# A change to a kernel

A Trainium2 kernel in Tile for eight cores. Each change is traced through the code before it is run; then its result is given, and at the end why.

## The inputs

From the reference program:

~~~python
D_MODEL = 2048
BATCH = 1
SEQ = 256
DEPTH = 1
N_META = 16
HEAD_DIM = 64
MIX_WIDTH = D_MODEL
RWKV_WIDTH = MIX_WIDTH // 2
SB_WIDTH = MIX_WIDTH - RWKV_WIDTH
RWKV_HEADS = RWKV_WIDTH // HEAD_DIM
SB_HEADS = SB_WIDTH // HEAD_DIM
DECAY_LORA = 64
ICLR_LORA = 64
GATE_LORA = 160
RWKV_COLS = 3 * RWKV_WIDTH + DECAY_LORA + ICLR_LORA + GATE_LORA
SB_COLS = 3 * SB_WIDTH
IN_COLS = RWKV_COLS + SB_COLS
D_FF = ((8 * D_MODEL // 3 + 255) // 256) * 256
CONV_WIDTH = 3
SB_BLOCK = 128
DEEPNORM_ALPHA = (2.0 * DEPTH) ** 0.25
DEEPNORM_BETA = (8.0 * DEPTH) ** -0.25
LN_EPS = 1e-5
GN_EPS = 64e-5
RMS_EPS = 1e-6
kernel_name = "hymba_rwkv7_stickbreak_deepnorm_convffn"
_first_inputs = setup_float32
_narrow_inputs = setup_float32
~~~

## The kernel

This version passes the check below. Parts that the changes do not touch are left out, as marked.

~~~python
import math
import ml_dtypes
import numpy as np
import concourse.bass as bass
import concourse.tile as tile
from concourse import mybir
AF = mybir.ActivationFunctionType
OP = mybir.AluOpType
BF = mybir.dt.bfloat16
F32 = mybir.dt.float32
GR = [list(range(8))]
T = 272
# ... lines 13 to 15 left out
LAM = math.exp(-0.5)
CH = [(0, 96), (96, 192), (192, 272)]
# ... lines 18 to 28 left out
class _Consts:
    def __init__(self):
        self.cols, self.off, self.n = [], {}, 0
    def add(self, name, a):
        b = np.zeros((128, a.shape[1]), np.float32)
        b[: a.shape[0]] = a
        self.off[name] = (self.n, a.shape[1])
        self.cols.append(b)
        self.n += a.shape[1]
    def table(self):
        return np.concatenate(self.cols, axis=1)
def _consts():
    i = np.arange(128)
    c = _Consts()
    blk = (i[:, None] // 64 == i[None, :] // 64).astype(np.float32)
    c.add("blk", blk)
    c.add("cen", np.eye(128) - blk / 64)
    c.add("blk64", blk / 64)
    c.add("ntri", -(i[:, None] >= i[None, :]).astype(np.float32))
    c.add("nones", -np.ones((128, 128)))
# ... lines 49 to 58 stand in the diff
    for p in range(128):
        for t in range(2):
            sel[p, t * 32 + 2 * (p % 16) + t] = 1
    c.add("sel", sel)
    f = _Consts()
    f.add("avg8", (i[:, None] // 8 == i[None, :] // 8) / 8.0)
    f.add("avg4", (i[:, None] % 32 == i[None, :] % 32) / 4.0)
    f.add("ones", np.ones((128, 128)))
    return c, f
def kernel(tc, ins, outs):
    _kernel(tc, ins, outs)
def _kernel(tc, ins, outs, dbg=None):
    nc = tc.nc
    V, S, G, P = nc.vector, nc.scalar, nc.gpsimd, nc.tensor
    out = outs[0]
    cb, cf = _consts()
    tab = nc.inline_tensor(cb.table().astype(ml_dtypes.bfloat16), name="ctab")
    tabf = nc.inline_tensor(cf.table().astype(np.float32), name="ftab")
    with tc.sbuf_pool(name="sb", bufs=1) as pool, tc.psum_pool(name="ps", bufs=1) as pp, tc.manual_schedule():
        def sb(name, shape, dt=BF, tag=None, bufs=None):
# ... lines 79 to 86 stand in the diff
        pid = nc.sync.partition_id()
        pidv = nc.vector.partition_id()
        pidg = nc.gpsimd.partition_id()
        X01 = sb("X01", [128, 2, 2048], tag="xf", bufs=1)
        x0, x1 = X01[:, 0, :], X01[:, 1, :]
        nc.sync.dma_start(out=x0, in_=ins["x"][0, 0:128, :])
        nc.sync.dma_start(out=x1, in_=ins["x"][0, 128:256, :])
        xm = sb("xm", [128, 256])
        rA, rB, rC, rD = sb("rA", [32, 128]), sb("rB", [32, 128]), sb("rC", [64, 128]), sb("rD", [32, 128])
        nc.scalar.dma_start(out=xm[:], in_=ins["meta_tokens"][:, :].rearrange("t (c f) -> (t c) f", f=256))
        nc.scalar.dma_start(out=rA[0:16, :], in_=ins["emb_ln_g"][:].rearrange("(k p) -> k p", p=128))
        nc.scalar.dma_start(out=rA[16:32, :], in_=ins["emb_ln_b"][:].rearrange("(k p) -> k p", p=128))
        CF = sb("cf", [128, cf.n], F32)
        nc.scalar.dma_start(out=CF[:], in_=tabf[:, :])
        S.preload_act_table_set("natural_log_exp_and_others")
        w_in = ins["w_in"][0]
        wl = sb("wl", [128, 16, 288], tag="wl", bufs=1)
        nc.sync.dma_start(out=wl[:], in_=w_in[:, 3072:3360].rearrange("(k p) n -> p k n", p=128))
        W = {}
        Wall = sb("Wall", [128, 6, 16, 128], tag="big", bufs=1)
        CB = sb("cb", [128, cb.n])
# ... lines 108 to 114 stand in the diff
        G.memset(ident, 1.0)
        G.affine_select(ident, ident, [[1, 128]], OP.is_equal, 0.0, base=0, channel_multiplier=-1)
        V.memset(rB[:], 0.0)
        V.memset(rC[:], 0.0)
        V.memset(rD[:], 0.0)
        eps = sb("eps", [128, 4], F32)
        V.memset(eps[:, 0:1], 1e-5)
        V.memset(eps[:, 1:2], 64e-5)
        V.memset(eps[:, 2:3], 1e-6)
        V.memset(eps[:, 3:4], 8 * math.log(2.0))
        mu = ins["rwkv_mu"]
        w2a2 = sb("w2a2", [128, 128])
        G.dma_start(out=rB[0:3, :], in_=mu[0, 0:3072].rearrange("(k c) -> k c", c=1024)[:, bass.ds(pidg * 128, 128)])
        G.dma_start(out=rB[3:5, :], in_=mu[0, 3072:3328].rearrange("(k p) -> k p", p=128))
        for r, n in ((5, "rwkv_w0"), (6, "rwkv_a0"), (7, "rwkv_k_k"), (8, "rwkv_k_a")):
            G.dma_start(out=rB[r:r + 1, :], in_=ins[n][0:1, :])
        G.dma_start(out=w2a2[0:64, :], in_=ins["rwkv_w2"][0])
        G.dma_start(out=w2a2[64:128, :], in_=ins["rwkv_a2"][0])
        nc.sync.dma_start(out=CB[:], in_=tab[:, :])
        G.memset(Wall[0:1, 0, 0, 0:1], 0.0)
# ... lines 135 to 137 left out
        loadw("sq", 3360)
        loadw("sk", 4384)
        loadw("sv", 5408)
        nc.sync.dma_start(out=rD[0:1, :], in_=ins["rwkv_r_k"][0:1, :, :].rearrange("a h d -> a (h d)"))
        for r, n in ((1, "rwkv_gn_g"), (2, "rwkv_gn_b"), (3, "sb_norm_g")):
            nc.sync.dma_start(out=rD[r:r + 1, :], in_=ins[n][0:1, :])
        nc.sync.dma_start(out=rD[4:5, 0:32], in_=mu[0:1, 3328:3360])
# ... lines 145 to 154 left out
        nc.sync.dma_start(out=rC[0:16, :], in_=ins["ln1_g"][0, :].rearrange("(k p) -> k p", p=128))
        nc.sync.dma_start(out=rC[16:32, :], in_=ins["ln1_b"][0, :].rearrange("(k p) -> k p", p=128))
        for i in range(3):
            nc.sync.dma_start(out=rC[32 + 6 * i: 37 + 6 * i, :], in_=ins["ffn_conv_w"][0, i, 0:640].rearrange("(k p) -> k p", p=128))
            nc.sync.dma_start(out=rC[37 + 6 * i: 38 + 6 * i, 0:64], in_=ins["ffn_conv_w"][0, i:i + 1, 640:704])
        nc.sync.dma_start(out=rC[50:55, :], in_=ins["ffn_conv_b"][0, 0:640].rearrange("(k p) -> k p", p=128))
        nc.sync.dma_start(out=rC[55:56, 0:64], in_=ins["ffn_conv_b"][0:1, 640:704])
        nc.sync.dma_start(out=rC[56:58, :], in_=ins["ln1_g"][0, bass.ds(pid * 256, 256)].rearrange("(k p) -> k p", p=128))
        st = sb("st", [128, 9, 6], F32)
        mv = sb("mv", [128, 3, 2], F32)
        rstd = sb("rstd", [128, 3], F32)
        nmr = sb("nmr", [128, 3], F32)
        def rs_nm(i):
            S.activation(rstd[:, i:i + 1], mv[:, i, 1:2], AF.Ln, bias=eps[:, 0:1])
            S.activation(rstd[:, i:i + 1], rstd[:, i:i + 1], AF.Exp, scale=-0.5)
        def nrm(i, ap):
# ... lines 171 to 180 stand in the diff
            V.bn_stats(st[:, c, :], x0[:, 512 * c:512 * c + 512])
        V.bn_aggr(mv[:, 0, :], st[:, 0:4, :])
        rs_nm(0)
        junk = hT[:].rearrange("p k t -> p (k t)")[:, 0:1024]
        ac = sb("ac", [128, 2], F32)
        S.activation(junk, x1[:, 1024:2048], AF.Identity, scale=1.0 / 2048, accum_out=ac[:, 0:1])
        S.activation(junk, x1[:, 1024:2048], AF.Square, scale=2048.0 ** -0.5, accum_out=ac[:, 1:2])
        for c in range(2):
            V.bn_stats(st[:, 4 + c, :], x1[:, 512 * c:512 * c + 512])
        V.bn_aggr(mv[:, 1, :], st[:, 4:6, :])
        V.bn_stats(st[:, 8, :], xm[:])
        V.bn_aggr(mv[:, 2, :], st[:, 8:9, :])
# ... lines 193 to 201 stand in the diff
        V.scalar_tensor_tensor(e1[:, 0:1], mv[:, 1, 0:1], mv[:, 1, 0:1], mv[:, 1, 1:2], OP.mult, OP.add)
        V.scalar_tensor_tensor(mv[:, 1, 0:1], mv[:, 1, 0:1], 0.5, ac[:, 0:1], OP.mult, OP.add)
        V.scalar_tensor_tensor(e1[:, 1:2], e1[:, 0:1], 0.5, ac[:, 1:2], OP.mult, OP.add)
# ... lines 205 to 215 stand in the diff
        V.tensor_tensor(mm2[:], mv[:, 2, 0:1], mv[:, 2, 0:1], OP.mult)
        V.tensor_tensor(mv[:, 2, 1:2], mp[:, 1:2], mm2[:], OP.subtract)
        rs_nm(2)
        S.preload_act_table_set("sigmoid_and_others")
        nrm(1, x1)
# ... lines 221 to 515 stand in the diff
                else:
# ... lines 517 to 524 stand in the diff
        pc = ps()
        P.matmul(pc[:, 0:T], lhsT=C("cen"), rhs=yb[:], start=True, stop=True)
        ysq = sb("ysq", [128, T])
        S.activation(ysq[:], pc[:, 0:T], AF.Square)
        pv = ps()
        P.matmul(pv[:, 0:T], lhsT=C("blk64"), rhs=ysq[:], start=True, stop=True)
        grs = sb("grs", [128, T], F32, "q2", 1)
        S.activation(grs[:], pv[:, 0:T], AF.Ln, bias=eps[:, 1:2])
        S.activation(grs[:], grs[:], AF.Exp, scale=-0.5)
        gt = sb("gt", [128, T], F32, "q3", 1)
        V.scalar_tensor_tensor(gt[:], pc[:, 0:T], colD[:, 1:2], grs[:], OP.mult, OP.mult)
        V.scalar_tensor_tensor(gt[:], gt[:], colD[:, 2:3], bon[:], OP.add, OP.add)
        V.tensor_tensor(yrw[:], gt[:, T0:T], gg[:, T0:T], OP.mult)
        dump("yrw", yrw[:])
        ES = sb("ES", [128, 2, 8, N1], tag="es", bufs=1)
        esb, erw = ES[:, 0], ES[:, 1]
        def allgather(dst, src, pat="R p f -> S p R f"):
            with tc.collective(replica_groups=GR, shared_outs=[dst], sems=1) as cc:
                (r,) = cc.sems
                inc = cc.remote_dma_broadcast_einops(dst, src, remote_sem=r, repeat=pat)
# ... lines 545 to 551 left out
        wd = sb("wd", [128, 6, 2048], tag="big", bufs=1)
# ... lines 553 to 555 left out
        for n in ("ln1_g", "ln1_b", "ln2_g", "ln2_b"):
            bc[n] = sb("bc_" + n, [128, 512])
            for g in range(4):
                nc.sync.dma_start(out=bc[n][32 * g:32 * g + 32, :], in_=ins[n][0:1, 512 * g:512 * g + 512].broadcast_to([32, 512]))
        U = sb("U", [128, 8, 2, N1 + 2], tag="wl", bufs=1)
        V.tensor_copy(U[:, :, :, N1:N1 + 1], colC[:, 0:16].rearrange("p (r m) -> p r m", m=2).unsqueeze(3))
        V.tensor_copy(U[:, :, :, N1 + 1:N1 + 2], colC[:, 16:32].rearrange("p (r m) -> p r m", m=2).unsqueeze(3))
        ub, uq, ug = sb("ub", [128, 2, N1]), sb("uq", [128, 2, N1]), sb("ug", [128, 2, N1])
        hown = sb("hown", [128, 2, N1])
        V.tensor_copy(hown[:], hT[:, bass.ds(pidv * 2, 2), T0:T])
        for m in range(2):
            a = ps()
            for k in list(range(8, 16)) + list(range(8)):
                src = erw[:, k, :] if k < 8 else esb[:, k - 8, :]
                P.matmul(a[:, 0:N1], lhsT=wo[:, k, 128 * m:128 * m + 128], rhs=src, start=k == 8, stop=k == 7)
            V.scalar_tensor_tensor(ub[:, m, :], hown[:, m, :], ALPHA, a[:, 0:N1], OP.mult, OP.add)
            S.activation(uq[:, m, :], ub[:, m, :], AF.Square)
            V.tensor_scalar(ug[:, m, :], ub[:, m, :], colC[:, 56 + m:57 + m], None, OP.mult)
# ... lines 574 to 576 left out
        for i, t in enumerate((ub, uq)):
# ... lines 578 to 580 left out
            S.copy(strow[:, i * N1:(i + 1) * N1], a[0:1, 0:N1])
# ... lines 582 to 587 left out
        mean, rs1, mr1 = sb("mean", [128, T], F32, "q5", 1)[:, 0:N1], sb("rs1", [128, T], F32, "q6", 1)[:, 0:N1], sb("mr1", [128, T], F32, "q7", 1)[:, 0:N1]
        S.mul(mean[:], p1[:, 0:N1], 1.0 / 2048)
        S.activation(mr1[:], mean[:], AF.Square)
        V.scalar_tensor_tensor(rs1[:], p2[:, 0:N1], 1.0 / 2048, mr1[:], OP.mult, OP.subtract)
        V.tensor_scalar(rs1[:], rs1[:], 0.0, 1e-5, OP.max, OP.add)
        S.activation(rs1[:], rs1[:], AF.Ln)
        S.activation(rs1[:], rs1[:], AF.Exp, scale=-0.5)
# ... lines 595 to 601 left out
        pr = ps()
        for z in range(2):
            P.matmul(pr[:, z:z + 1], lhsT=ro[:, z].rearrange("p g t -> p (g t)"), rhs=Cf("ones")[0:1, 0:1], start=True, stop=True)
        rsc = sb("rsc", [128, 2], F32)
        V.tensor_copy(rsc[:, 0:1], pr[:, 0:1])
        V.tensor_scalar(rsc[:, 1:2], pr[:, 1:2], -ALPHA, None, OP.mult)
        pr = ps()
        for g in range(4):
            for j in range(4):
                P.matmul(pr[32 * g:32 * g + 32, 128 * j:128 * j + 128], lhsT=uo[:, 4 * g + j, :], rhs=ident, start=True, stop=True)
        res = sb("res", [128, 512], F32)
        V.tensor_scalar(res[:], pr[:], rsc[:, 0:1], ALPHA, OP.mult, OP.mult)
# ... lines 614 to 617 left out
        cw = lambda i, t: colC[:, 32 + 6 * i + t: 33 + 6 * i + t]
        V.tensor_tensor(wsum[:], colC[:, 32:38], colC[:, 38:44], OP.add)
        V.tensor_tensor(wsum[:], wsum[:], colC[:, 44:50], OP.add)
        act = sb("act", [128, 6, 256])
        Uk = U[:].rearrange("p r m f -> p (r m) f")
        def up(lo):
            a = ps()
            for k in range(16):
                P.matmul(a[:, 0:N1 + 2], lhsT=wu[:, k, lo:lo + 128], rhs=Uk[:, k, :], start=k == 0, stop=k == 15)
            return a
        for t in (5, 0, 1, 2, 3, 4):
# ... lines 629 to 631 left out
            go, vo = slice(0, n), (slice(64, 128) if t == 5 else slice(0, 128))
            cc_ = sb("cc%d" % t, [128, 4], F32)
            V.tensor_scalar(cc_[0:n, 0:1], pg_[go, N1:N1 + 1], -1.0, None, OP.mult)
            V.scalar_tensor_tensor(cc_[0:n, 1:2], pg_[go, N1 + 1:N1 + 2], wsum[0:n, t:t + 1], colC[0:n, 50 + t:51 + t], OP.mult, OP.add)
            V.tensor_scalar(cc_[0:n, 2:3], pv_[vo, N1:N1 + 1], -1.0, None, OP.mult)
            V.tensor_copy(cc_[0:n, 3:4], pv_[vo, N1 + 1:N1 + 2])
            gt_ = sb("gt%d" % t, [128, N1], F32, "fgt", 2)
            V.tensor_tensor(gt_[0:n], pg_[go, 0:N1], rs1[0:n], OP.mult)
            V.scalar_tensor_tensor(gt_[0:n], mr1[0:n], cc_[0:n, 0:1], gt_[0:n], OP.mult, OP.add)
            sv_ = sb("sv%d" % t, [128, 256], F32, "fsv", 2)
            S.activation(sv_[0:n], gt_[0:n, 0:256], AF.Copy, scale=cw(0, t)[0:n])
            V.scalar_tensor_tensor(sv_[0:n], gt_[0:n, 1:257], cw(1, t)[0:n], sv_[0:n], OP.mult, OP.add)
            V.scalar_tensor_tensor(sv_[0:n], gt_[0:n, 2:258], cw(2, t)[0:n], sv_[0:n], OP.mult, OP.add)
            sl_ = sb("sl%d" % t, [128, 256], F32, "fsl", 2)
            S.activation(sl_[0:n], sv_[0:n], AF.Silu, bias=cc_[0:n, 1:2])
            vt_ = sb("vt%d" % t, [128, 256], F32, "fvt", 2)
# ... lines 648 to 655 left out
        sel = C("sel").rearrange("p (t m) -> p t m", t=2)
        PA = sb("PA", [128, 4, 2, 512], tag="hT", bufs=1)
        RE = sb("RE", [128, 4, 2, 512], tag="es", bufs=1)
        for j in range(4):
            part, recv = PA[:, j], RE[:, j]
            for t in range(2):
                a = ps()
                for i, k in enumerate((5, 0, 1, 2, 3, 4)):
                    n = 64 if k == 5 else 128
                    P.matmul(a[:], lhsT=av[0:n, k, t], rhs=wv[0:n, k, j], start=i == 0, stop=i == 5)
                (V.tensor_copy if t else S.copy)(part[:, t, :], a[:])
            with tc.collective(replica_groups=GR, shared_outs=[recv], sems=1) as cc:
                (r,) = cc.sems
                inc = cc.remote_dma_broadcast_einops(recv, part, remote_sem=r, rearrange="R (S i) t c -> S (R i) t c", sizes={"S": 8, "i": 16})
# ... lines 670 to 683 left out
        V.scalar_tensor_tensor(f4[:, 2:3], f4[:, 0:1], f4[:, 0:1], f4[:, 1:2], OP.mult, OP.subtract)
# ... lines 685 to 696 left out
~~~

## The check

Each version is built for the chip and then run in the instruction-level simulator with its race detector on. The run must end, and the outputs must be finite and agree with the reference within bounds. A version can fail by a data race, a semaphore race, a deadlock, NaN or inf, wrong values, a read of memory that it has not written, or a refusal by the build. The simulator fills memory that was never written with NaN and refuses most reads of bytes that still belong to an earlier tile. Tile gives a tile its slot at its first write; tiles of one tag take their slots in the order in which the code first writes them, while other ready work may be reordered; a deadlock over slots is found when the kernel is built.

## Change 1, to the kernel above

~~~diff
--- before.py
+++ after.py
@@ -49,10 +49,13 @@
     s = np.arange(96)
     su = (s[:, None] < s[None, :]).astype(np.float32)
     iu = (s[:, None] <= s[None, :]).astype(np.float32)
-    c.add("m4", np.concatenate([-su, iu, su, iu], axis=1))
     off = lambda m: ((s[:, None] // (2 * m) == s[None, :] // (2 * m)) & (s[:, None] // m % 2 == 1) & (s[None, :] // m % 2 == 0)).astype(np.float32)
-    c.add("nm1", -off(1))
-    c.add("m1t", off(1).T)
+    c.add("m2", np.concatenate([-(su + np.eye(96)), -(off(1) + np.eye(96))], axis=1))
+    c.add("m3", np.concatenate([iu, su, iu], axis=1))
+    c.add("lv1t", off(1).T + np.eye(96))
+    p = np.arange(128)
+    e1 = np.concatenate([(s[None, :] == p[:, None] % 64), (s[None, :] == 64 + p[:, None] % 64)], axis=1).astype(np.float32)
+    c.add("em", np.concatenate([e1, -e1], axis=1))
     for m in (2, 4, 8, 16, 32, 64):
         c.add("lv%d" % m, off(m) + np.eye(96))
     sel = np.zeros((128, 64))
@@ -79,8 +82,8 @@
             if tag is None:
                 return pool.tile(shape, dt, name=name)
             return pool.tile(shape, dt, name=name, tag=tag, bufs=bufs)
-        def ps(shape=(128, 512), dt=F32, tag="ps", bufs=4):
-            return pp.tile(list(shape), dt, name=tag, tag=tag, bufs=bufs)
+        def ps(shape=(128, 512), dt=F32, tag="ps"):
+            return pp.tile(list(shape), dt, name=tag, tag=tag, bufs={"ps": 4, "pz": 3, "pj": 1}[tag])
         def dump(name, ap):
             if dbg is not None and name in dbg:
                 nc.sync.dma_start(out=dbg[name][:], in_=ap)
@@ -108,7 +111,7 @@
         def loadw(n, o):
             W[n] = Wall[:, len(W)]
             nc.sync.dma_start(out=W[n], in_=w_in[:, bass.ds(pid * 128 + o, 128)].rearrange("(k p) n -> p k n", p=128))
-        C = lambda n: CB[:, cb.off[n][0]: cb.off[n][0] + cb.off[n][1]]
+        C = lambda n: CB[0:96 if n[0] in "ml" else 128, cb.off[n][0]: cb.off[n][0] + cb.off[n][1]]
         Cf = lambda n: CF[:, cf.off[n][0]: cf.off[n][0] + cf.off[n][1]]
         idt = sb("idt", [128, 128])
         ident = idt[:]
@@ -171,10 +174,16 @@
             V.scalar_tensor_tensor(nmr[:, i:i + 1], mv[:, i, 0:1], -1.0, rstd[:, i:i + 1], OP.mult, OP.mult)
             V.tensor_scalar(ap, ap, rstd[:, i:i + 1], nmr[:, i:i + 1], OP.mult, OP.add)
         hT = sb("hT", [128, 16, T], tag="hT", bufs=1)
+        TP = 288
         cs = sb("cs", [128, 290], F32)
+        sg = sb("sg", [128, TP], F32)
+        km, rm = sb("km", [128, TP], F32), sb("rm", [128, TP], F32)
+        rn, aa = sb("rn", [128, TP], F32, "q1", 1), sb("aa", [128, TP], F32)
+        vm = sb("vm", [128, TP])
+        for t_ in (sg, km, rm, rn, aa, vm):
+            G.memset(t_[:, T:TP], 0.0)
         V.memset(cs[:, 0:1], 0.0)
-        V.memset(cs[:, T + 1:290], 0.0)
-        wm = ps(tag="pz", bufs=2)
+        wm = ps(tag="pj")
         for i in range(12):
             P.matmul(wm[:], lhsT=ident, rhs=x0[:, 512 * (i % 4):512 * (i % 4) + 512], start=True, stop=True)
         for c in range(4):
@@ -193,9 +202,9 @@
         me = sb("me", [128, 2], F32)
         V.tensor_copy(me[:, 0:1], mv[:, 2, 0:1])
         V.scalar_tensor_tensor(me[:, 1:2], mv[:, 2, 0:1], mv[:, 2, 0:1], mv[:, 2, 1:2], OP.mult, OP.add)
-        mp = ps(tag="pz", bufs=2)
+        mp = ps(tag="pj")
         P.matmul(mp[:, 0:2], lhsT=Cf("avg8"), rhs=me[:], start=True, stop=True)
-        rp = ps([128, 1024], BF, "pz", 2)
+        rp = ps([128, 1024], BF, "pz")
         P.transpose(rp[:, 0:32], rA[:], ident[0:32, 0:32])
         nrm(0, x0)
         e1 = sb("e1", [128, 2], F32)
@@ -205,11 +214,12 @@
         V.scalar_tensor_tensor(e1[:, 0:1], mv[:, 1, 0:1], mv[:, 1, 0:1], e1[:, 1:2], OP.mult, OP.subtract)
         V.tensor_scalar(mv[:, 1, 1:2], e1[:, 0:1], -1.0, 0.0, OP.mult, OP.max)
         rs_nm(1)
+        KT = ((0, 3), (3, 6), (6, 9), (9, 13), (13, 16))
         pts = []
-        for k4 in range(4):
-            pt = ps([128, 4, 256], BF, "ps", 4)
-            for kk in range(4):
-                P.transpose(pt[:, kk, 0:128], x0[:, 512 * k4 + 128 * kk:512 * k4 + 128 * kk + 128], ident)
+        for i, (k0, k1) in enumerate(KT):
+            pt = ps([128, 4, 256], BF, "ps" if i < 4 else "pz")
+            for k in range(k0, k1):
+                P.transpose(pt[:, k - k0, 0:128], x0[:, 128 * k:128 * k + 128], ident)
             pts.append(pt)
         mm2 = sb("mm2", [128, 1], F32)
         V.tensor_copy(mv[:, 2, 0:1], mp[:, 0:1])
@@ -221,295 +231,338 @@
         colA = sb("colA", [128, 32], F32)
         V.tensor_copy(colA[:], rp[:, 0:32])
         nrm(2, xm[:])
-        pm = ps([128, 1024], BF, "pz", 2)
+        pm = ps([128, 1024], BF, "pz")
         for h in range(2):
             P.transpose(pm[:, 128 * h:128 * h + 128], xm[:, 128 * h:128 * h + 128], ident)
         hm = sb("hm", [128, 2, 8, 16], F32)
         gv = colA[:, 0:16].rearrange("p (c h) -> p h c", h=2)
         bv = colA[:, 16:32].rearrange("p (c h) -> p h c", h=2)
-        for k4 in range(4):
-            pt = pts[k4]
-            for kk in range(4):
-                k = 4 * k4 + kk
-                P.transpose(pt[:, kk, 128:256], x1[:, 128 * k:128 * k + 128], ident)
-            for kk in range(4):
-                k = 4 * k4 + kk
-                if k % 2 == 0 or k == 15:
-                    V.tensor_scalar(hT[:, k, 16:T], pt[:, kk, :], colA[:, k:k + 1], colA[:, 16 + k:17 + k], OP.mult, OP.add)
+        for h in range(2):
+            V.tensor_tensor(hm[:, h], pm[:, 128 * h:128 * h + 128].rearrange("p (t c) -> p c t", c=8), gv[:, h, :].unsqueeze(2).broadcast_to([128, 8, 16]), OP.mult)
+            G.tensor_tensor(hT[:, h::2, 0:16], hm[:, h], bv[:, h, :].unsqueeze(2).broadcast_to([128, 8, 16]), OP.add)
+        for i, (k0, k1) in enumerate(KT):
+            pt = pts[i]
+            for k in range(k0, k1):
+                P.transpose(pt[:, k - k0, 128:256], x1[:, 128 * k:128 * k + 128], ident)
+        for i, (k0, k1) in enumerate(KT):
+            pt = pts[i]
+            for k in range(k0, k1):
+                if i % 2 == 0:
+                    V.tensor_scalar(hT[:, k, 16:T], pt[:, k - k0, :], colA[:, k:k + 1], colA[:, 16 + k:17 + k], OP.mult, OP.add)
                 else:
-                    S.activation(hT[:, k, 16:T], pt[:, kk, :], AF.Identity, bias=colA[:, 16 + k:17 + k], scale=colA[:, k:k + 1])
-            if k4 == 1:
-                for h in range(2):
-                    V.tensor_tensor(hm[:, h], pm[:, 128 * h:128 * h + 128].rearrange("p (t c) -> p c t", c=8), gv[:, h, :].unsqueeze(2).broadcast_to([128, 8, 16]), OP.mult)
-                    G.tensor_tensor(hT[:, h::2, 0:16], hm[:, h], bv[:, h, :].unsqueeze(2).broadcast_to([128, 8, 16]), OP.add)
+                    S.activation(hT[:, k, 16:T], pt[:, k - k0, :], AF.Identity, bias=colA[:, 16 + k:17 + k], scale=colA[:, k:k + 1])
         dump("hT", hT[:])
-        rp2 = ps([128, 1024], BF, "pz", 2)
+        rp2 = ps([128, 1024], BF, "pj")
         P.transpose(rp2[:, 0:32], rB[:], ident[0:32, 0:32])
         colB = sb("colB", [128, 32], F32)
         V.tensor_copy(colB[:], rp2[:, 0:32])
         omm = sb("omm", [128, 8], F32)
         V.tensor_scalar(omm[:, 0:5], colB[:, 0:5], -1.0, 1.0, OP.mult, OP.add)
         V.tensor_scalar(omm[:, 6:7], colB[:, 8:9], -1.0, 1.0, OP.mult, OP.add)
-        def projg(a, w, lo, n):
-            for k in range(16):
+        colD = sb("colD", [128, 32], F32)
+        colC = sb("colC", [128, 64], F32)
+        def proj(a, w, lo, n, ks=range(16)):
+            for k in ks:
                 P.matmul(a[0:n, 0:T], lhsT=w[:, k, lo:lo + n], rhs=hT[:, k, :], start=k == 0, stop=k == 15)
-                if k % 4 == 3:
-                    yield
-        def proj(w, lo, n):
-            a = ps()
-            for _ in projg(a, w, lo, n):
-                pass
             return a
-        colD = sb("colD", [128, 32], F32)
-        def mix(a, i, n, name):
-            t = sb(name, [128, T], F32, {"l1": "q1", "l2": "q2", "l3": "q3"}.get(name), 1)
+        def mixa(t, a, i, n, eng):
+            if eng == "act":
+                S.activation(t[0:n, 0:T], a[0:n, 0:T], AF.Identity, scale=omm[0:n, i:i + 1])
+            else:
+                V.tensor_scalar(t[0:n, 0:T], a[0:n, 0:T], omm[0:n, i:i + 1], None, OP.mult)
+        def mixb(t, a, i, n, o=None):
+            o = t if o is None else o
             m = colB[0:n, i:i + 1] if i < 5 else colD[0:n, 4:5]
-            S.activation(t[0:n, :], a[0:n, 0:T], AF.Identity, scale=omm[0:n, i:i + 1])
-            V.scalar_tensor_tensor(t[0:n, 1:T], a[0:n, 0:T - 1], m, t[0:n, 1:T], OP.mult, OP.add)
-            return t
+            V.scalar_tensor_tensor(o[0:n, 1:T], a[0:n, 0:T - 1], m, t[0:n, 1:T], OP.mult, OP.add)
         yrw = sb("yrw", [128, N1])
         ysb = sb("ysb", [128, N1])
         gg = sb("gg", [128, T])
-        colC = sb("colC", [128, 64], F32)
-        ST = [(0, 128), (128, 256), (256, 272)]
-        def side():
-            a = ps([128, 1024], BF, "pz", 2)
-            P.transpose(a[:, 0:32], rD[:], ident[0:32, 0:32])
-            V.tensor_copy(colD[:], a[:, 0:32])
-            V.tensor_scalar(omm[:, 5:6], colD[:, 4:5], -1.0, 1.0, OP.mult, OP.add)
-            qT, kT = sb("qT", [128, T]), sb("kT", [128, T])
-            a = ps(tag="pz", bufs=2)
-            yield from projg(a, W["sq"], 0, 128)
-            S.mul(qT[:], a[:, 0:T], 0.125)
-            a = ps(tag="pz", bufs=2)
-            yield from projg(a, W["sk"], 0, 128)
-            S.copy(kT[:], a[:, 0:T])
-            vt = sb("vt", [128, 3, 128])
-            for i, (s0, s1) in enumerate(ST):
-                a = ps(tag="pz", bufs=2)
-                for k in range(16):
-                    P.matmul(a[0:s1 - s0, 0:128], lhsT=hT[:, k, s0:s1], rhs=W["sv"][:, k, :], start=k == 0, stop=k == 15)
-                    if k % 8 == 7:
-                        yield
-                S.copy(vt[0:s1 - s0, i, :], a[0:s1 - s0, 0:128])
-            lg = sb("lg", [128, 2, T])
-            for j, (lo, n) in enumerate(((128, 128), (256, 32))):
-                a = ps(tag="pz", bufs=2)
-                yield from projg(a, wl, lo, n)
-                t = mix(a, 4 + j, n, "l%d" % (2 + j))
-                G.tensor_scalar(t[0:n], t[0:n], -1.0, 40.0, OP.mult, OP.min)
-                yield
-                S.activation(t[0:n], t[0:n], AF.Exp)
-                S.activation(t[0:n], t[0:n], AF.Ln, bias=1.0)
-                S.activation(lg[0:n, j, :], t[0:n], AF.Exp, scale=-1.0)
-                yield
-            a = ps(tag="pz", bufs=2)
+        qT, kT = sb("qT", [128, T]), sb("kT", [128, T])
+        vt = sb("vt", [128, 3, 128])
+        lg = sb("lg", [128, 2, T])
+        VK = (0, 128, 144)
+        def projs():
+            yield
+            a = ps(tag="pj")
+            for j in range(0, 16, 4):
+                proj(a, wl, 128, 128, range(j, j + 4))
+                yield
+            t = sb("l2", [128, T], F32, "l2", 1)
+            mixa(t, a, 4, 128, "act")
+            mixb(t, a, 4, 128)
+            yield
+            G.tensor_scalar(t[:], t[:], -1.0, 40.0, OP.mult, OP.min)
+            a = ps(tag="pj")
+            for j in range(0, 16, 4):
+                proj(a, wl, 256, 32, range(j, j + 4))
+                yield
+                if j == 0:
+                    S.activation(t[:], t[:], AF.Exp)
+                if j == 4:
+                    S.activation(t[:], t[:], AF.Ln, bias=1.0)
+                if j == 8:
+                    S.activation(lg[:, 0, :], t[:], AF.Exp, scale=-1.0)
+            t = sb("l3", [32, T], F32, "l3", 1)
+            mixa(t, a, 5, 32, "act")
+            mixb(t, a, 5, 32)
+            yield
+            G.tensor_scalar(t[:], t[:], -1.0, 40.0, OP.mult, OP.min)
+            for i in range(3):
+                a = ps(tag="pj")
+                for j in range(0, 16, 8):
+                    for k in range(j, j + 8):
+                        P.matmul(a[:, 0:128], lhsT=hT[:, k, VK[i]:VK[i] + 128], rhs=W["sv"][:, k, :], start=k == 0, stop=k == 15)
+                    yield
+                S.copy(vt[:, i, :], a[:, 0:128])
+                if i == 0:
+                    S.activation(t[:], t[:], AF.Exp)
+                if i == 1:
+                    S.activation(t[:], t[:], AF.Ln, bias=1.0)
+                if i == 2:
+                    S.activation(lg[0:32, 1, :], t[:], AF.Exp, scale=-1.0)
+            a = ps([128, 1024], BF, "pj")
+            P.transpose(a[:, 0:64], rC[:], ident[0:64, 0:64])
+            yield
+            S.copy(colC[:], a[:, 0:64])
+            a = ps(tag="pj")
             P.matmul(a[:, 0:T], lhsT=g2[:, 0, :], rhs=lg[:, 0, :], start=True, stop=False)
             P.matmul(a[:, 0:T], lhsT=g2[0:32, 1, :], rhs=lg[0:32, 1, :], start=False, stop=True)
+            yield
             S.copy(gg[:], a[:, 0:T])
-            a = ps([128, 1024], BF, "pz", 2)
-            P.transpose(a[:, 0:64], rC[:], ident[0:64, 0:64])
-            S.copy(colC[:], a[:, 0:64])
-            yield
-            po = ps(tag="po", bufs=1)
-            for h in range(2):
-                d = slice(64 * h, 64 * h + 64)
-                SP = []
-                for i, (s0, s1) in enumerate(ST):
-                    m, n = s1 - s0, T - s0
-                    z = ps(tag="pz", bufs=2)
-                    P.matmul(z[0:m, 0:n], lhsT=kT[d, s0:s1], rhs=qT[d, s0:T], start=True, stop=True)
-                    e = sb("e%d%d" % (h, i), [128, T], F32, "e", 2)
-                    S.activation(e[0:m, 0:n], z[0:m, 0:n], AF.Abs)
-                    S.activation(e[0:m, 0:n], e[0:m, 0:n], AF.Exp, scale=-1.0)
-                    S.activation(e[0:m, 0:n], e[0:m, 0:n], AF.Ln, bias=1.0)
-                    sp = sb("sp%d%d" % (h, i), [128, T])
-                    V.scalar_tensor_tensor(sp[0:m, 0:n], z[0:m, 0:n], 0.0, e[0:m, 0:n], OP.max, OP.add)
-                    G.affine_select(sp[0:m, 0:m], sp[0:m, 0:m], [[1, m]], OP.is_gt, 0.0, base=0, channel_multiplier=-1)
-                    SP.append(sp)
-                    yield
-                AT = []
-                for i, (s0, s1) in enumerate(ST):
-                    m, n = s1 - s0, T - s0
-                    z = ps(tag="pz", bufs=2)
-                    P.matmul(z[0:m, 0:n], lhsT=kT[d, s0:s1], rhs=qT[d, s0:T], start=True, stop=False)
-                    P.matmul(z[0:m, 0:n], lhsT=C("ntri")[0:m, 0:m], rhs=SP[i][0:m, 0:n], start=False, stop=i == 2)
-                    for j in range(i + 1, 3):
-                        j0, j1 = ST[j]
-                        P.matmul(z[0:m, j0 - s0:n], lhsT=C("nones")[0:j1 - j0, 0:m], rhs=SP[j][0:j1 - j0, 0:T - j0], start=False, stop=j == 2)
-                    at = sb("at%d%d" % (h, i), [128, T], BF, "at", 3)
-                    S.activation(at[0:m, 0:n], z[0:m, 0:n], AF.Exp)
-                    G.affine_select(at[0:m, 0:m], at[0:m, 0:m], [[1, m]], OP.is_gt, 0.0, base=0, channel_multiplier=-1)
-                    AT.append(at)
-                    yield
-                for i, (s0, s1) in enumerate(ST):
-                    m, n = s1 - s0, T - s0
-                    P.matmul(po[d, s0:T], lhsT=vt[0:m, i, d], rhs=AT[i][0:m, 0:n], start=i == 0, stop=i == 2)
+        def attn():
+            HD = (slice(0, 64), slice(64, 128))
+            z, e, s0, A0 = [], [], [], []
+            W1 = T + 160
+            def scores(d, st):
+                a = ps(tag="pz")
+                P.matmul(a[:, 0:T], lhsT=kT[d, 0:128], rhs=qT[d, :], start=True, stop=False)
+                P.matmul(a[:, T:T + 144], lhsT=kT[d, 128:256], rhs=qT[d, 128:T], start=False, stop=False)
+                P.matmul(a[:, T + 144:W1], lhsT=kT[d, 144:272], rhs=qT[d, 256:T], start=False, stop=st)
+                return a
+            def mask(t):
+                for o in (0, T):
+                    G.affine_select(t[:, o:o + 128], t[:, o:o + 128], [[1, 128]], OP.is_gt, 0.0, base=0, channel_multiplier=-1)
+                l = t[:, T + 144:W1]
+                G.affine_select(l, l, [[1, 16]], OP.is_gt, 0.0, base=112, channel_multiplier=-1)
+                G.affine_select(l, l, [[0, 16]], OP.is_ge, 0.0, base=-112, channel_multiplier=1)
+            for h in range(2):
+                z.append(scores(HD[h], True))
+                e.append(sb("e%d" % h, [128, W1], F32, "fgt", 2))
+                s0.append(sb("s0%d" % h, [128, W1], BF, "fsv", 2))
+                A0.append(sb("a0%d" % h, [128, W1], BF, "fsl", 2))
+            yield
+            for h in range(2):
+                V.tensor_scalar(e[h][:], z[h][:, 0:W1], 40.0, None, OP.min)
+                yield
+            for h in range(2):
+                S.activation(e[h][:], e[h][:], AF.Exp)
+                yield
+                S.activation(e[h][:], e[h][:], AF.Ln, bias=1.0)
+                yield
+            for h in range(2):
+                V.tensor_tensor(s0[h][:], z[h][:, 0:W1], e[h][:], OP.max)
+                yield
+                mask(s0[h])
+            yield
+            Z = []
+            for h in range(2):
+                a = scores(HD[h], False)
+                s1, s2 = s0[h][:, T:T + 144], s0[h][:, T + 144:W1]
+                P.matmul(a[:, 0:T], lhsT=C("ntri"), rhs=s0[h][:, 0:T], start=False, stop=False)
+                P.matmul(a[:, 128:T], lhsT=C("nones"), rhs=s1, start=False, stop=False)
+                P.matmul(a[:, 256:T], lhsT=C("nones"), rhs=s2, start=False, stop=False)
+                P.matmul(a[:, T:W1], lhsT=C("ntri"), rhs=s0[h][:, T:W1], start=False, stop=False)
+                P.matmul(a[:, T + 128:T + 144], lhsT=C("nones"), rhs=s2, start=False, stop=True)
+                Z.append(a)
+                yield
+            for h in range(2):
+                S.activation(A0[h][:], Z[h][:, 0:W1], AF.Exp)
+                yield
+                mask(A0[h])
+            yield
+            po = ps(tag="pz")
+            for h in range(2):
+                d = HD[h]
+                P.matmul(po[d, 0:T], lhsT=vt[:, 0, d], rhs=A0[h][:, 0:T], start=True, stop=False)
+                P.matmul(po[d, 128:T], lhsT=vt[:, 1, d], rhs=A0[h][:, T:T + 144], start=False, stop=False)
+                P.matmul(po[d, 256:T], lhsT=vt[:, 2, d], rhs=A0[h][:, T + 144:W1], start=False, stop=True)
                 yield
             osq = sb("osq", [128, T])
             S.activation(osq[:], po[:, 0:T], AF.Square)
             yield
-            pv = ps(tag="pz", bufs=2)
+            pv = ps(tag="pz")
             P.matmul(pv[:, 0:T], lhsT=C("blk64"), rhs=osq[:], start=True, stop=True)
+            yield
             ors = sb("ors", [128, T], F32)
             S.activation(ors[:], pv[:, 0:T], AF.Ln, bias=eps[:, 2:3])
             S.activation(ors[:], ors[:], AF.Exp, scale=-0.5)
+            yield
             V.scalar_tensor_tensor(ysb[:], po[:, T0:T], colD[:, 3:4], ors[:, T0:T], OP.mult, OP.mult)
             dump("ysb", ysb[:])
-        sg_ = side()
-        def pump(n=1):
-            for _ in range(n):
-                next(sg_, None)
-        l1 = mix(proj(wl, 0, 128), 3, 128, "l1")
+        sproj, sattn = projs(), attn()
+        def pump(which="ab"):
+            if "a" in which:
+                next(sproj, None)
+            if "b" in which:
+                next(sattn, None)
+        l1 = sb("l1", [128, T], F32, "q2", 1)
+        a1 = proj(ps(), wl, 0, 128)
+        mixa(l1, a1, 3, 128, "act")
+        mixb(l1, a1, 3, 128)
         la = sb("la", [128, T])
         S.activation(la[0:64, :], l1[0:64, :], AF.Tanh)
-        V.tensor_copy(la[64:128, :], l1[64:128, :])
-        ak = proj(W["k"], 0, 128)
-        km = mix(ak, 1, 128, "km")
+        G.tensor_copy(la[64:128, :], l1[64:128, :])
+        ak = proj(ps(), W["k"], 0, 128)
+        px = ps(tag="pz")
+        P.matmul(px[:, 0:T], lhsT=w2a2[0:64, :], rhs=la[0:64, :], start=True, stop=True)
+        S.activation(sg[:, 0:T], px[:, 0:T], AF.Sigmoid, bias=colB[:, 5:6])
+        pa = ps(tag="pz")
+        P.matmul(pa[:, 0:T], lhsT=w2a2[64:128, :], rhs=la[64:128, :], start=True, stop=True)
+        S.activation(aa[:, 0:T], pa[:, 0:T], AF.Sigmoid, bias=colB[:, 6:7])
+        mixa(km, ak, 1, 128, "dve")
+        mixb(km, ak, 1, 128)
         ksq = sb("ksq", [128, T])
-        S.activation(ksq[:], km[:], AF.Square, scale=colB[:, 7:8])
-        px = ps()
-        P.matmul(px[:, 0:T], lhsT=w2a2[0:64, :], rhs=la[0:64, :], start=True, stop=True)
-        sg = sb("sg", [128, T], F32)
-        S.activation(sg[:], px[:, 0:T], AF.Sigmoid, bias=colB[:, 5:6])
-        pa = ps()
-        P.matmul(pa[:, 0:T], lhsT=w2a2[64:128, :], rhs=la[64:128, :], start=True, stop=True)
-        aa = sb("aa", [128, T], F32)
-        S.activation(aa[:], pa[:, 0:T], AF.Sigmoid, bias=colB[:, 6:7])
+        S.activation(ksq[:], km[:, 0:T], AF.Square, scale=colB[:, 7:8])
         S.preload_act_table_set("natural_log_exp_and_others")
-        NC = 3
-        V.tensor_tensor_scan(cs[:, 1:T + 1], sg[:], sg[:], 0.0, OP.add, OP.bypass)
-        mid = sb("mid", [128, 4], F32)
-        for c, (a, b) in enumerate(CH):
-            V.tensor_copy(mid[:, c:c + 1], cs[:, (a + b) // 2:(a + b) // 2 + 1])
-        csm = sb("csm", [128, 2, 288], F32)
-        mb = mid[:, 0:3].unsqueeze(2).broadcast_to([128, 3, 96])
-        V.tensor_tensor(csm[:, 1, :].rearrange("p (c t) -> p c t", c=3), cs[:, 1:289].rearrange("p (c t) -> p c t", c=3), mb, OP.subtract)
-        V.tensor_tensor(csm[:, 0, :].rearrange("p (c t) -> p c t", c=3), cs[:, 0:288].rearrange("p (c t) -> p c t", c=3), mb, OP.subtract)
+        ar = proj(ps(), W["r"], 0, 128)
+        pk = ps(tag="pz")
+        P.matmul(pk[:, 0:T], lhsT=C("blk"), rhs=ksq[:], start=True, stop=True)
+        V.tensor_tensor_scan(cs[:, 1:TP + 1], sg[:], sg[:], 0.0, OP.add, OP.bypass)
+        E = sb("E", [128, 3, 97], F32)
+        csm = sb("csm", [128, 3, 97], F32)
+        for c in range(3):
+            V.tensor_scalar(csm[:, c, :], cs[:, 96 * c:96 * c + 97], cs[:, 96 * c + 48:96 * c + 49], None, OP.subtract)
         ff = sb("ff", [128, 2], F32)
-        V.tensor_tensor(ff[:], mid[:, 1:3], mid[:, 0:2], OP.subtract)
-        Ew, Ei, Ep = sb("Ew", [128, T], F32, "q5", 1), sb("Ei", [128, T], F32, "q6", 1), sb("Ep", [128, T], F32, "q7", 1)
-        S.activation(Ei[:], csm[:, 1, 0:T], AF.Exp, scale=LAM)
-        S.activation(Ep[:], csm[:, 0, 0:T], AF.Exp, scale=-LAM)
-        S.activation(Ew[:], csm[:, 1, 0:T], AF.Exp, scale=-LAM)
+        V.tensor_tensor(ff[:], cs[:, 144:241:96], cs[:, 48:145:96], OP.subtract)
+        V.tensor_scalar(rn[:, 0:T], pk[:, 0:T], 1e-24, 65536.0, OP.max, OP.mult)
+        t1 = sb("t1", [128, TP], F32)
+        G.tensor_scalar(t1[:], aa[:], colB[:, 8:9], omm[:, 6:7], OP.mult, OP.add)
+        kp = sb("kp", [128, TP], F32)
+        G.tensor_tensor(kp[:], km[:], t1[:], OP.mult)
+        Ei = sb("Ei", [128, 3, 96], F32)
+        S.activation(Ei[:], csm[:, :, 1:97], AF.Exp, scale=LAM)
+        S.activation(rn[:, 0:T], rn[:, 0:T], AF.Ln)
+        S.activation(rn[:, 0:T], rn[:, 0:T], AF.Exp, scale=-0.5, bias=eps[:, 3:4])
+        S.activation(E[:], csm[:], AF.Exp, scale=-LAM)
         S.activation(ff[:], ff[:], AF.Exp, scale=-LAM)
-        ar = proj(W["r"], 0, 128)
-        pk = ps()
-        P.matmul(pk[:, 0:T], lhsT=C("blk"), rhs=ksq[:], start=True, stop=True)
-        rn = sb("rn", [128, T], F32, "q1", 1)
-        V.tensor_scalar(rn[:], pk[:, 0:T], 1e-24, 65536.0, OP.max, OP.mult)
-        S.activation(rn[:], rn[:], AF.Ln)
-        S.activation(rn[:], rn[:], AF.Exp, scale=-0.5, bias=eps[:, 3:4])
-        t1 = sb("t1", [128, T], F32)
-        G.tensor_scalar(t1[:], aa[:], colB[:, 8:9], omm[:, 6:7], OP.mult, OP.add)
-        kp = sb("kp", [128, T], F32)
-        G.tensor_tensor(kp[:], km[:], t1[:], OP.mult)
-        rm = mix(ar, 0, 128, "rm")
-        kkn = sb("kkn", [128, T], F32)
-        KR = sb("KR", [128, 2, T])
-        BK = sb("BK", [128, 2, T])
+        mixa(rm, ar, 0, 128, "act")
+        r3 = lambda ap: ap.rearrange("p (c t) -> p c t", c=3)
+        G.tensor_tensor(r3(aa[:]), r3(aa[:]), Ei[:], OP.mult)
+        kkn = sb("kkn", [128, TP], F32)
+        KR = sb("KR", [128, 2, TP])
+        BK = sb("BK", [128, 2, TP])
         V.scalar_tensor_tensor(kkn[:], km[:], colB[:, 7:8], rn[:], OP.mult, OP.mult)
-        V.tensor_tensor(KR[:, 0, :], kkn[:], Ep[:], OP.mult)
-        V.tensor_tensor(aa[:], aa[:], Ei[:], OP.mult)
+        V.tensor_tensor(r3(KR[:, 0, :]), r3(kkn[:]), E[:, :, 0:96], OP.mult)
         V.tensor_tensor(BK[:, 0, :], kkn[:], aa[:], OP.mult)
-        V.tensor_tensor(KR[:, 1, :], rm[:], Ew[:], OP.mult)
-        V.tensor_tensor(BK[:, 1, :], kp[:], Ei[:], OP.mult)
-        av_ = proj(W["v"], 0, 128)
-        vm32 = mix(av_, 2, 128, "vm32")
-        vm = sb("vm", [128, T])
-        G.tensor_copy(vm[:], vm32[:])
+        mixb(rm, ar, 0, 128)
+        V.tensor_tensor(r3(KR[:, 1, :]), r3(rm[:]), E[:, :, 1:97], OP.mult)
+        G.tensor_tensor(r3(BK[:, 1, :]), r3(kp[:]), Ei[:], OP.mult)
+        av_ = proj(ps(), W["v"], 0, 128)
+        vm32 = sb("vm32", [128, T], F32)
+        mixa(vm32, av_, 2, 128, "act")
+        mixb(vm32, av_, 2, 128, vm)
+        G.tensor_copy(vm[:, 0:1], vm32[:, 0:1])
         rk = sb("rk", [128, T])
-        G.tensor_tensor(rk[:], rm[:], kp[:], OP.mult)
-        pump(8)
-        m4 = C("m4")
-        GA, X, NI, TK = [], [], [], []
-        for c, (a, b) in enumerate(CH):
-            n = b - a
-            ga = sb("ga%d" % c, [96, 2, 4, 96])
-            xx = sb("xx%d" % c, [96, 2, 2, 96])
-            ni = sb("ni%d" % c, [96, 2, 96])
+        G.tensor_tensor(rk[:], rm[:, 0:T], kp[:, 0:T], OP.mult)
+        aq = proj(ps(tag="pj"), W["sq"], 0, 128)
+        S.mul(qT[:], aq[:, 0:T], 0.125)
+        ask = proj(ps(tag="pj"), W["sk"], 0, 128)
+        S.copy(kT[:], ask[:, 0:T])
+        NH = 96
+        CS = [(0, 96), (96, 192), (192, 288)]
+        GA, XN, XT, NI, TK = [], [], [], [], []
+        em = C("em").rearrange("p (s t) -> p s t", s=4)
+        for c, (a, b) in enumerate(CS):
+            nx = sb("nx%d" % c, [96, 2, 2, 96])
+            xt_ = sb("xt%d" % c, [96, 2, 96])
             for h in range(2):
                 d = slice(64 * h, 64 * h + 64)
                 pq = ps()
-                P.matmul(pq[0:n, 0:2 * n], lhsT=BK[d, 0, a:b], rhs=KR[d, :, a:b], start=True, stop=True)
-                P.matmul(pq[0:n, 2 * n:4 * n], lhsT=BK[d, 1, a:b], rhs=KR[d, :, a:b], start=True, stop=True)
-                V.tensor_tensor(ga[0:n, h, :, 0:n], pq[0:n, 0:4 * n].rearrange("p (g t) -> p g t", g=4), m4[0:n].rearrange("p (g t) -> p g t", g=4)[:, :, 0:n], OP.mult)
-                pc = ps()
-                P.matmul(pc[0:n, 0:n], lhsT=KR[d, 0, a:b], rhs=BK[d, 0, a:b], start=True, stop=True)
-                V.tensor_tensor(xx[0:n, h, 0, 0:n], pc[0:n, 0:n], C("nm1")[0:n, 0:n], OP.mult)
-            idb = ident[0:n, 0:n].unsqueeze(1).broadcast_to([n, 2, n])
-            V.tensor_tensor(xx[0:n, :, 1, 0:n], ga[0:n, :, 0, 0:n], C("m1t")[0:n, 0:n].unsqueeze(1).broadcast_to([n, 2, n]), OP.mult)
-            for z in range(2):
-                G.tensor_tensor(xx[0:n, :, z, 0:n], xx[0:n, :, z, 0:n], idb, OP.add)
-            G.tensor_tensor(ni[0:n, :, 0:n], ga[0:n, :, 0, 0:n], idb, OP.add)
-            GA.append(ga); X.append(xx); NI.append(ni)
-            pump(2)
-        for c, (a, b) in enumerate(CH):
-            n = b - a
+                P.matmul(pq[0:96, 0:96], lhsT=BK[d, 0, a:b], rhs=KR[d, 0, a:b], start=True, stop=False)
+                P.matmul(pq[0:96, 96:192], lhsT=KR[d, 0, a:b], rhs=BK[d, 0, a:b], start=False, stop=False)
+                for z in range(2):
+                    P.matmul(pq[0:96, 0:96], lhsT=em[d, z, :], rhs=em[d, 2 + z, :], start=False, stop=False)
+                    P.matmul(pq[0:96, 96:192], lhsT=em[d, z, :], rhs=em[d, 2 + z, :], start=False, stop=z == 1)
+                V.tensor_tensor(nx[:, h].rearrange("p s t -> p (s t)"), pq[0:96, 0:192], C("m2"), OP.mult)
+            V.tensor_tensor(xt_[:], nx[:, :, 0, :], C("lv1t").unsqueeze(1).broadcast_to([96, 2, 96]), OP.mult)
+            NI.append(nx[:, :, 0, :]); XN.append(nx[:, :, 1, :]); XT.append(xt_[:])
+            if c == 1:
+                pd = ps([128, 1024], BF, "pj")
+                P.transpose(pd[:, 0:32], rD[:], ident[0:32, 0:32])
+                S.copy(colD[:], pd[:, 0:32])
+                G.tensor_scalar(omm[:, 5:6], colD[:, 4:5], -1.0, 1.0, OP.mult, OP.add)
+            pump("b")
+        def gram2(c):
+            a, b = CS[c]
+            ga = sb("ga%d" % c, [96, 2, 3, 96])
+            for h in range(2):
+                d = slice(64 * h, 64 * h + 64)
+                pq = ps()
+                P.matmul(pq[0:96, 0:96], lhsT=BK[d, 0, a:b], rhs=KR[d, 1, a:b], start=True, stop=True)
+                P.matmul(pq[0:96, 96:288], lhsT=BK[d, 1, a:b], rhs=KR[d, :, a:b], start=True, stop=True)
+                V.tensor_tensor(ga[:, h].rearrange("p s t -> p (s t)"), pq[0:96, 0:288], C("m3"), OP.mult)
+            GA.append(ga)
+        def toks(c):
+            a, b = CS[c]
             pt = ps([128, 1024], BF)
-            P.transpose(pt[0:n, 0:128], vm[:, a:b], ident)
-            P.transpose(pt[0:n, 128:256], BK[:, 0, a:b], ident)
-            P.transpose(pt[0:n, 256:384], BK[:, 1, a:b], ident)
+            P.transpose(pt[0:96, 0:128], vm[:, a:b], ident)
+            P.transpose(pt[0:96, 128:256], BK[:, 0, a:b], ident)
+            P.transpose(pt[0:96, 256:384], BK[:, 1, a:b], ident)
             tk = sb("tk%d" % c, [96, 3, 128])
-            S.copy(tk[0:n].rearrange("p a b -> p (a b)"), pt[0:n, 0:384])
+            S.copy(tk[:].rearrange("p a b -> p (a b)"), pt[0:96, 0:384])
             TK.append(tk)
-        for m in (2, 4, 8, 16, 32, 64):
+        for li, m in enumerate((2, 4, 8, 16, 32, 64)):
             PB = []
-            for c, (a, b) in enumerate(CH):
-                n = b - a
+            for c in range(3):
                 pq = ps()
                 for h in range(2):
-                    P.matmul(pq[0:n, h * n:h * n + n], lhsT=NI[c][0:n, h, 0:n], rhs=X[c][0:n, h, 0, 0:n], start=True, stop=True)
+                    P.matmul(pq[0:96, h * 96:h * 96 + 96], lhsT=NI[c][:, h, :], rhs=XN[c][:, h, :], start=True, stop=True)
                 pbt = sb("pb%d_%d" % (m, c), [96, 2, 96], BF, "pb%d" % c, 2)
-                V.tensor_tensor(pbt[0:n, :, 0:n], pq[0:n, 0:2 * n].rearrange("p (h t) -> p h t", h=2), C("lv%d" % m)[0:n, 0:n].unsqueeze(1).broadcast_to([n, 2, n]), OP.mult)
+                V.tensor_tensor(pbt[:], pq[0:96, 0:192].rearrange("p (h t) -> p h t", h=2), C("lv%d" % m).unsqueeze(1).broadcast_to([96, 2, 96]), OP.mult)
                 PB.append(pbt)
-            pump(2)
-            for c, (a, b) in enumerate(CH):
-                n = b - a
+            pump("a")
+            for c in range(3):
                 pbt = PB[c]
                 pr = ps()
                 for h in range(2):
-                    P.matmul(pr[0:n, h * 2 * n:h * 2 * n + n], lhsT=X[c][0:n, h, 1, 0:n], rhs=pbt[0:n, h, 0:n], start=True, stop=True)
-                    P.matmul(pr[0:n, h * 2 * n + n:h * 2 * n + 2 * n], lhsT=pbt[0:n, h, 0:n], rhs=X[c][0:n, h, 1, 0:n], start=True, stop=True)
+                    P.matmul(pr[0:96, h * 192:h * 192 + 96], lhsT=XT[c][:, h, :], rhs=pbt[:, h, :], start=True, stop=True)
+                    P.matmul(pr[0:96, h * 192 + 96:h * 192 + 192], lhsT=pbt[:, h, :], rhs=XT[c][:, h, :], start=True, stop=True)
                 xn_ = sb("x%d_%d" % (m, c), [96, 2, 2, 96], BF, "xl%d" % c, 2)
-                src = pr[0:n, 0:4 * n].rearrange("p (h z t) -> p h z t", h=2, z=2)
-                (S.copy if c != 1 else V.tensor_copy)(xn_[0:n, :, :, 0:n], src)
-                X[c] = xn_
-            pump(2)
+                (S.copy if c != 1 else V.tensor_copy)(xn_[:].rearrange("p h z t -> p (h z t)"), pr[0:96, 0:384])
+                XN[c], XT[c] = xn_[:, :, 0, :], xn_[:, :, 1, :]
+            if li < 3:
+                toks(li)
+            elif li < 6:
+                gram2(li - 3)
+            pump("ab")
+            pump("b")
         rkw = sb("rkw", [128, 128])
         G.tensor_scalar(rkw[:], C("blk"), colD[:, 0:1], None, OP.mult)
         pb = ps()
         P.matmul(pb[:, 0:T], lhsT=rkw[:], rhs=rk[:], start=True, stop=True)
         bon = sb("bon", [128, T], F32)
-        V.tensor_tensor(bon[:], pb[:, 0:T], vm32[:], OP.mult)
-        py = ps(tag="py", bufs=1)
+        V.tensor_tensor(bon[:], pb[:, 0:T], vm[:, 0:T], OP.mult)
+        py = ps(tag="pz")
         Sst = None
-        for c, (a, b) in enumerate(CH):
-            n = b - a
+        for c, (a, b) in enumerate(CS):
             pr = ps()
             for h in range(2):
                 d = slice(64 * h, 64 * h + 64)
-                P.matmul(pr[0:n, d], lhsT=GA[c][0:n, h, 2, 0:n], rhs=TK[c][0:n, 0, d], start=h == 0, stop=c == 0 and h == 1)
+                P.matmul(pr[0:96, d], lhsT=GA[c][:, h, 1, :], rhs=TK[c][:, 0, d], start=h == 0, stop=c == 0 and h == 1)
             if c:
-                P.matmul(pr[0:n, 0:128], lhsT=KR[:, 0, a:b], rhs=Sst[:], start=False, stop=True)
+                P.matmul(pr[0:96, 0:128], lhsT=KR[:, 0, a:b], rhs=Sst[:], start=False, stop=True)
             rh = sb("rh%d" % c, [96, 128])
-            V.tensor_copy(rh[0:n, :], pr[0:n, 0:128])
+            V.tensor_copy(rh[:], pr[0:96, 0:128])
             pu = ps()
             for h in range(2):
                 d = slice(64 * h, 64 * h + 64)
-                P.matmul(pu[0:n, d], lhsT=X[c][0:n, h, 1, 0:n], rhs=rh[0:n, d], start=True, stop=True)
+                P.matmul(pu[0:96, d], lhsT=XT[c][:, h, :], rhs=rh[:, d], start=True, stop=True)
             u = sb("u%d" % c, [96, 128])
-            V.tensor_scalar(u[0:n, :], pu[0:n, 0:128], -1.0, None, OP.mult)
-            for h in range(2):
-                d = slice(64 * h, 64 * h + 64)
-                P.matmul(py[d, a:b], lhsT=TK[c][0:n, 0, d], rhs=GA[c][0:n, h, 3, 0:n], start=True, stop=False)
-                P.matmul(py[d, a:b], lhsT=u[0:n, d], rhs=GA[c][0:n, h, 1, 0:n], start=False, stop=c == 0)
-            if c:
-                P.matmul(py[:, a:b], lhsT=Sst[:], rhs=KR[:, 1, a:b], start=False, stop=True)
+            V.tensor_scalar(u[:], pu[0:96, 0:128], -1.0, None, OP.mult)
             if c < 2:
                 pS = ps()
-                P.matmul(pS[:, 0:128], lhsT=TK[c][0:n, 2, :], rhs=TK[c][0:n, 0, :], start=True, stop=False)
-                P.matmul(pS[:, 0:128], lhsT=TK[c][0:n, 1, :], rhs=u[0:n, :], start=False, stop=True)
+                P.matmul(pS[:, 0:128], lhsT=TK[c][:, 2, :], rhs=TK[c][:, 0, :], start=True, stop=False)
+                P.matmul(pS[:, 0:128], lhsT=TK[c][:, 1, :], rhs=u[:], start=False, stop=True)
                 s2 = sb("S%d" % c, [128, 128])
                 if c == 0:
                     V.scalar_tensor_tensor(s2[:], pS[:, 0:128], ff[:, 0:1], C("blk"), OP.mult, OP.mult)
@@ -517,8 +570,17 @@
                     sf = sb("sf", [128, 128], F32)
                     V.scalar_tensor_tensor(sf[:], pS[:, 0:128], ff[:, c:c + 1], C("blk"), OP.mult, OP.mult)
                     V.scalar_tensor_tensor(s2[:], Sst[:], ff[:, c:c + 1], sf[:], OP.mult, OP.add)
+            for h in range(2):
+                d = slice(64 * h, 64 * h + 64)
+                P.matmul(py[d, a:b], lhsT=TK[c][:, 0, d], rhs=GA[c][:, h, 2, :], start=True, stop=False)
+                P.matmul(py[d, a:b], lhsT=u[:, d], rhs=GA[c][:, h, 0, :], start=False, stop=c == 0)
+            if c:
+                P.matmul(py[:, a:b], lhsT=Sst[:], rhs=KR[:, 1, a:b], start=False, stop=True)
+            if c < 2:
                 Sst = s2
-        pump(100)
+            pump("ab")
+        for _ in range(60):
+            pump("ab")
         yb = sb("yb", [128, T])
         S.copy(yb[:], py[:, 0:T])
         dump("yb", yb[:])
~~~

### Trace

1. Hunks in the diff's order:
 - Constants: `m4`, `nm1`, `m1t` become `m2`, `m3`, `lv1t`, `em`.
 - `ps()`: tag counts become ps 4, pz 3, pj 1; `po` and `py` lose their own tags.
 - `C` limits rows to 96 for names starting with m or l.
 - Early SBUF tiles `sg`, `km`, `rm`, `rn`, `aa`, `vm` get width TP=288 and GpSimd memsets on columns 272:288.
 - `wm`, `mp`, `rp2` move to pj; transposes of x go into five groups `KT`, four in ps and one in pz.
 - `side()` splits into `projs()` and `attn()`, advanced by `pump(which)`; `colD` is made in the Gram loop.
 - Chunks become 3 x 96 over `CS`; `gram2` and `toks` are called inside the level loop.
 - The state chain moves the `py` matmuls after `pS`, puts `py` in pz and pumps each trip; then 60 pumps drain both generators.

2. Constants. Which rows does `C` give? `C("m2")`, `C("m3")`, `C("lv1t")`, `C("lv2")` give 96 rows, matching their [96, ...] operands. "blk", "ntri", "nones", "em", "sel", "cen" begin with other letters and keep 128. `m2` has 192 columns, matching `pq[0:96, 0:192]`; `m3` has 288, matching `pq[0:96, 0:288]`. `em` has 4 x 96 columns, as its rearrange wants. Closed.

3. Banks. 4 + 3 + 1 = 8 slots of one 2 KiB bank, and the Trainium skill's PSUM page gives 8 banks per partition. `[128, 4, 256]` in BF is 2048 bytes, one bank. Fits.

4. Do the early pz and pj tiles cycle? pj: `wm` has no reader, so it frees after its matmuls; `mp` is read into `mm2` and `mv`; `rp2` follows, copied to `colB`. pz: `rp`, `pts[4]`, `pm` fill three slots. `px` takes the first freed one after the `colA` copy, `pa` and `pk` the next two, after the `hm` products and the `KT` evacuation. None of those readers needs a later pz tile. Closed.

5. Padding. `sg`, `km`, `rm`, `rn`, `aa`, `vm` have 272:288 zeroed, and their main writes cover 0:272. `mixb` into `vm` writes 1:272, and `G.tensor_copy(vm[:, 0:1], vm32[:, 0:1])` fills column 0. `cs[:, 1:TP + 1]` is written whole, and `cs[:, 0:1]` by memset. `t1`, `kp`, `kkn`, `KR`, `BK` are written over 288 columns, so the slices 192:288 read written bytes.

6. Score matmuls. `scores` starts with `start=True` on 0:272, then two matmuls with `start=False` on 272:416 and 416:432. Is the second piece summed with stale data? The first clears the whole bank's bits over the written quadrants, so the other columns overwrite on first touch, as the PSUM page of the Trainium skill states. The later ntri and nones matmuls then add. The output of 128 rows covers all quadrants. In `po`, the two heads use partitions 0:64 and 64:128, distinct quadrants. Closed.

7. `colD` now comes from the Gram loop at c == 1. Its readers are `omm[:, 5:6]`, the `l3` mix (projs call 11), `rkw`, and the last `ysb` line. All are issued later. `colC` is copied inside projs and read after the drain. Closed.

8. Now the generators. Which call of each does what? Attention yields: scores 1; the two min operations 2, 3; exp and ln for both heads 4 to 7; max 8, 9; bare yield 10; Z matmuls 11, 12; exp 13, 14; bare yield 15. So call 16 runs `po = ps(tag="pz")` and, for h = 0, the matmuls with `lhsT=vt[:, 0, d]`, `vt[:, 1, d]`, `vt[:, 2, d]`. Call 17 does h = 1.

9. Projection yields: bare yield 1; `l2` projection in four pieces 2 to 5; mix 6; `l3` projection 7 to 10; mix 11; then for each i of `vt` two matmul halves, i = 0 at 12 and 13, i = 1 at 14 and 15, i = 2 at 16 and 17. `S.copy(vt[:, i, :], a[:, 0:128])` follows the second yield of its i, so `vt[:, 0]` is written in call 14, `vt[:, 1]` in call 16, `vt[:, 2]` in call 18.

10. How many calls has each had? The Gram loop pumps "b" three times: attn 3, projs 0. Each of six levels runs `pump("a")`, `pump("ab")`, `pump("b")`: 2 for each generator per level. After level 2: attn 5, projs 2; after level 16: attn 11, projs 8; after level 64: attn 15, projs 12. No other pump lies before the state chain.

11. Chain, c = 0: `pump("ab")` advances projs to call 13 (second half of i = 0, stopping before the copy) and attn to call 16. That call issues three matmuls reading `vt[:, 0, 0:64]`, `vt[:, 1, 0:64]`, `vt[:, 2, 0:64]`. Has anything written `vt`? It is declared by `vt = sb("vt", [128, 3, 128])`, with no memset; its only writes are the three copies in projs, the first at call 14. None has been issued. At c = 1, projs call 14 writes `vt[:, 0]`, and attn call 17 reads all three parts with two still unwritten.

12. Can reordering rescue this? The dependence is drawn from program order: the matmul comes first, so the later ScalarE copy becomes a write after a read and must wait for the matmul. `tc.manual_schedule()` also stands around the code. The old `side()` ran the three `vt` copies before its attention part in one generator; the split removed that order and no printed line restores it. `vt` has no tag and gets no slot until that first copy. The fault holds on every schedule.

13. Remaining places, briefly. `py` in pz: z0, z1, Z0, Z1 rotate through three slots, `py` takes z1's, `po` takes Z0's after exp call 13, `pv` takes Z1's; no cycle shows. `V.tensor_tensor(s0[h][:], z[h][:, 0:W1], e[h][:], OP.max)` has one PSUM input, so it is legal. `affine_select` on GpSimd touches SBUF only.

14. Weighing: the certain fault is the PE reading `vt` before any write, met at the first chain trip. NaN would follow from it, but the read itself is refused first. The builder might instead object to a tile read before it has a slot, as a deadlock or refusal, which is less likely. The forecast is a read of memory never written.

Verdict before the run: it reads memory that it has not written, or goes out of bounds (chance of passing: 4 in 100).

### Result

The version read memory that it had not written, or went out of bounds.

~~~text
concourse.bass_interp.WorkerFailure: Worker process crashed during simulation: 1 (exit code 1), 2 (exit code 1), 3 (exit code 1), 4 (exit code 1), 5 (exit code 1), 6 (exit code 1), 7 (exit code 1), 8 (exit code 1)
Worker 1 raised RuntimeError: Attempt to read data for sbuf tensor vt_331 (id: 49) accessed memory that's uninitialized
(The other workers' errors are in this exception's `raised`, and on stderr.)
~~~

## Why change 1 failed

Another version passed the same check. Against the failing version (the hunks that bear on the fault; 2 others are left out):

~~~diff
--- before.py
+++ after.py
@@ -283,6 +281,13 @@
         VK = (0, 128, 144)
         def projs():
             yield
+            for i in range(3):
+                a = ps(tag="pj")
+                for j in range(0, 16, 8):
+                    for k in range(j, j + 8):
+                        P.matmul(a[:, 0:128], lhsT=hT[:, k, VK[i]:VK[i] + 128], rhs=W["sv"][:, k, :], start=k == 0, stop=k == 15)
+                    yield
+                S.copy(vt[:, i, :], a[:, 0:128])
             a = ps(tag="pj")
             for j in range(0, 16, 4):
                 proj(a, wl, 128, 128, range(j, j + 4))
@@ -307,19 +312,10 @@
             mixb(t, a, 5, 32)
             yield
             G.tensor_scalar(t[:], t[:], -1.0, 40.0, OP.mult, OP.min)
-            for i in range(3):
-                a = ps(tag="pj")
-                for j in range(0, 16, 8):
-                    for k in range(j, j + 8):
-                        P.matmul(a[:, 0:128], lhsT=hT[:, k, VK[i]:VK[i] + 128], rhs=W["sv"][:, k, :], start=k == 0, stop=k == 15)
-                    yield
-                S.copy(vt[:, i, :], a[:, 0:128])
-                if i == 0:
-                    S.activation(t[:], t[:], AF.Exp)
-                if i == 1:
-                    S.activation(t[:], t[:], AF.Ln, bias=1.0)
-                if i == 2:
-                    S.activation(lg[0:32, 1, :], t[:], AF.Exp, scale=-1.0)
+            yield
+            S.activation(t[:], t[:], AF.Exp)
+            S.activation(t[:], t[:], AF.Ln, bias=1.0)
+            S.activation(lg[0:32, 1, :], t[:], AF.Exp, scale=-1.0)
             a = ps([128, 1024], BF, "pj")
             P.transpose(a[:, 0:64], rC[:], ident[0:64, 0:64])
             yield
~~~

The message names `vt_331` as uninitialized; in program order the first read of `vt` in the printed code is the matmul `P.matmul(po[d, 0:T], lhsT=vt[:, 0, d], ...)` for h = 0.

The change split `side()` into `projs()` and `attn()`, which `pump` advances separately. The only writes of `vt` are `S.copy(vt[:, i, :], a[:, 0:128])`, run in `projs` calls 14, 16 and 18. The `po` matmuls run in `attn` calls 16 and 17. The Gram loop pumps "b" three times, and each of the six levels adds two calls to each generator: `attn` 15, `projs` 12. The first state-chain `pump("ab")` runs `projs` 13, which yields before the copy, then `attn` 16, which reads all three `vt` parts.

The rule, from the code and the message: the writer must be issued before the reader, since dependences follow program order. The old `side()` ran the copies earlier in the same generator.

The repair puts the `vt` loop after the first `yield` of `projs`, so the copies run in calls 4, 6 and 8, the last in the level for m = 16, before `attn` 16. This is a cure. By the code a chip would also multiply by bytes that no copy had filled (not run), so a chip would be harmed.

The trace in hindsight. The forecast was right. Steps 8 to 11 decided it; their call counts recount exactly: `attn` 15 and `projs` 12 before the chain, the read in `attn` 16, the copies in `projs` 14, 16 and 18. Step 4 is false in "`mp` is read into `mm2` and `mv`": `mp` is read only into `mv`, and `mm2` is the product of `mv[:, 2, 0:1]` with itself. Step 7 is false in "Its readers are `omm[:, 5:6]`, ... and the last `ysb` line": the `gt` lines also read `colD[:, 1:2]` and `colD[:, 2:3]`, later too. Step 14's doubt over a builder refusal is settled: the build finished and the simulator refused the read. Its NaN remark is not run.

To carry over. When one generator is split into two that are pumped separately, count the calls each has had at every pump, and check that each buffer one writes is issued before the other reads it.
